# A change to a kernel

A Trainium2 kernel in raw Bass. Each change is traced through the code before it is run; then its result is given, and at the end why.

## The inputs

From the reference program:

~~~python
D_MODEL = 1024
BATCH = 1
SEQ = 256
DEPTH = 1
HEAD_DIM = 64
RWKV_HEADS = 6
RWKV_W = RWKV_HEADS * HEAD_DIM
D_DECAY_LORA = 64
D_AAA_LORA = 64
D_GATE_LORA = 128
RWKV_SPLITS = (RWKV_W, RWKV_W, RWKV_W, D_DECAY_LORA, D_AAA_LORA, D_GATE_LORA)
RWKV_COLS = sum(RWKV_SPLITS)
GN_EPS = 64e-5
NSA_Q_HEADS = 6
NSA_KV_GROUPS = 2
NSA_Q_PER_KV = NSA_Q_HEADS // NSA_KV_GROUPS
NSA_W = NSA_Q_HEADS * HEAD_DIM
NSA_KV_W = NSA_KV_GROUPS * HEAD_DIM
NSA_N_BRANCH = 3
NSA_SPLITS = (NSA_W,) + (NSA_KV_W,) * 6 + (NSA_Q_HEADS * NSA_N_BRANCH,)
NSA_COLS = sum(NSA_SPLITS)
CMP_LEN = 32
CMP_STRIDE = 16
CMP_HIDDEN = 128
SEL_LEN = 64
SEL_TOPK = 16
WINDOW = 512
Q_BLOCK = 64
FORCED_BONUS = 1e3
NEG_INF = -1e30
S5_GROUPS = 16
S5_CH = 16
S5_W = S5_GROUPS * S5_CH
S5_STATE = 64
DT_MIN = 0.001
DT_MAX = 0.1
D_MIX = RWKV_W + NSA_W + S5_W
N_IN = RWKV_COLS + NSA_COLS + S5_W
D_FF = 2816
CONV_W = 3
PLE_DIM = 256
NORM_EPS = 1e-6
DEPTH_2 = 2
N_POOL_LAYERS = DEPTH_2 // 2
ATTN_BLOCK = 128
def setup_inputs(seed=0):
    out = dict(first_inputs(seed))
    for name, value in second_inputs(seed + 1).items():
        if name != "x":
            out[name + "_2"] = value
    return out
def setup_inputs(seed=0):
    import zlib
    import numpy as np
    out = dict(_drawn_inputs(seed))
    spreads = {}
    factors = {'post_mix_norm': 3.738,
     'pre_ffn_norm': 3.498,
     'post_ffn_norm': 4.765,
     'rw_k_k': 7.73,
     'rw_k_a': 4.228,
     'rw_gn_w': 4.828,
     'rw_gn_b': 4.522,
     'cmp_pe_k': 64.0,
     'cmp_pe_v': 8.0,
     's5_lam_re': 64.0,
     's5_lam_im': 25.6,
     's5_log_dt': 26.544,
     's5_b_re': 36.896,
     's5_b_im': 35.752,
     's5_c_re': 36.808,
     's5_c_im': 36.28,
     'conv_b': 3.578,
     'ple_norm': 8.0,
     'ada_b_2': 3.27,
     'norm1_g_2': 7.089,
     'norm2_g_2': 4.892,
     'pool_scale_2': 3.654,
     'kv_norm_g_2': 8.0,
     'kv_ada_b_2': 8.0,
     'ffn_conv_b_2': 8.0}
    for name, (base, spread) in spreads.items():
        noise = np.random.default_rng([zlib.crc32(name.encode()), seed]).standard_normal(out[name].shape)
        drawn = base * np.exp(spread * noise) if base else spread * noise
        out[name] = __import__('jax').numpy.asarray(drawn.astype(out[name].dtype))
    for name, factor in factors.items():
        out[name] = (out[name] * factor).astype(out[name].dtype)
    return out
~~~

## The kernel

This version passes the check below. Parts that the changes do not touch are left out, as marked.

~~~python
import math
from contextlib import ExitStack
import concourse.bass as bass
from concourse import mybir
F32 = mybir.dt.float32
F32R = mybir.dt.float32r
ALU = mybir.AluOpType
ACT = mybir.ActivationFunctionType
AX = mybir.AxisListType
P = 128
T = 256
D = 1024
KT = D // P
# ... lines 14 to 53 left out
def two_block_kernel(nc, a, out):
    ctx = ExitStack()
    with ctx:
        sems = {}
        def sem(name):
            if name not in sems:
                sems[name] = ctx.enter_context(nc.semaphore(name))
            return sems[name]
# ... lines 62 to 120 left out
        banks = ctx.enter_context(nc.psum_tensor("banks", [P, BANKS, 512], F32))
# ... lines 122 to 191 left out
        hn2_lo, hn2_hi = parts("hn2_lo", 14400, KT, T), parts("hn2_hi", 16448, KT, T)
# ... lines 193 to 267 left out
        split = set()
        for nm, w, n in (("out", w_out, 4), ("pin", a["pool_w_in_2"][0], 4), ("pout", a["pool_w_out_2"][0], 4),
                         ("pleg", a["w_ple_gate"][0], 4), ("kv", a["w_kv_2"], 24), ("dq", a["attn_w_q_2"][0], 12),
                         ("do", a["attn_w_o_2"][0], 4)):
            for i in range(n):
                chunk_src[nm, i] = k256(w, i)
                split.add((nm, i))
        ffn_up = [a["w_up"][0], a["ffn_w_up_2"][0], a["ffn_w_up_2"][1]]
        ffn_down = [a["w_down"][0], a["ffn_w_down_2"][0], a["ffn_w_down_2"][1]]
        for f in range(3):
            for i in range(11):
                for x, nm in enumerate(("ug", "uu")):
                    chunk_src[nm, f, i] = k256(ffn_up[f], 11 * x + i)
                    split.add((nm, f, i))
            for m in range(4):
                for i in range(3):
                    chunk_src["down", f, m, i] = k256(ffn_down[f], m, 8 * i, min(8 * i + 8, FT))
                    split.add(("down", f, m, i))
        chunk_no, split_no = {}, {}
        chunk_landed, chunk_used = {}, {}
        used_at = {}
        def chunk_flat(key):
            n = sum(src.shape[1] * src.shape[2] for src in chunk_src[key])
            s = chunk_no[key] % SLOTS
            if key in early:
                return ring[:, s, 0:n], ring_lo[:, s, 0:n], early_hi[:, early.index(key) % 2, 0:n]
            return (ring[:, s, 0:n], ring_lo[:, s, 0:n],
                    ring_hi[:, (3, 2, 0, 1)[split_no[key] % HI_SLOTS], 0:n] if key in split_no else None)
        def chunk_view(key):
            flat = chunk_flat(key)[0]
            if len(chunk_src[key]) > 1:
                n = chunk_src[key][0].shape[2]
                whole = shaped(flat, KT, 256 // n, n)
                return [whole[:, :, i, :] for i in range(256 // n)]
            return [shaped(flat, *chunk_src[key][0].shape[1:])]
        job_no = {}
        psum_ready = sem("psum_ready")
        bank_free = [sem(f"bank_free{b}") for b in range(BANKS)]
        bank_no = {}
        def bank_of(job):
            return banks[:, bank_no[job], :]
        NORM_ORDER = (0, 1, 2, 4, 3, 5, 6, 7, 8, 9)
        def rs_of(i):
            return rs[:, 4:8] if i == 4 else rs[:, 0:4]
        free_rank = {}
        def given_back(job):
            if job[0] in ("wd", "xs"):
                i = job[1]
                if i in (1, 3):
                    return (sem("h_ready"), KT) if i == 1 else (sem("x_split"), KT * 4)
                if i == 4:
                    return sem("eb_scaled"), KT
# ... lines 320 to 326 stand in the diff
            if job[0] == "uu" and job[1] > 0:
                return sem("act_split"), FT * job[1] + job[2] + 1
            if job[0] == "pg":
                return sem("h_ready"), 2 * KT + job[1] + 1
            if job[0] == "pp":
                return sem("x_split"), KT * 5 + job[1] + 1
            if job[0] == "dt":
                return sem("x_split"), KT * 9 + 2 * job[1] + 2
            if job[0] == "gw":
                return sem("x_split"), KT + 6 + job[1]
            return None
        def freed(job):
            return given_back(job) or (bank_free[bank_no[job]], free_rank[job])
        pieces = []
        for name, src in vecs:
            r, n, k = row0[name], src.shape[0], 0
            while k < n:
                m = min(n - k, P - (r + k) % P)
                pieces.append((r + k, m, src[k:k + m, :]))
                k += m
        soon = [x for x in pieces if x[0] + x[1] <= 3 * P]
        later = [x for x in pieces if x not in soon]
        straddling = [x for x in later if x[0] < 3 * P]
        assert row0["conv_w"] <= 3 * P and not straddling
        soon_total, later_total = 16 * len(soon), 16 * len(later) + 16
        def proj_share(i):
            return (3, 3, 3, 3, 2, 2, 2, 0)[i % 8]
        conv_base = [0, 2 * FT, 3 * FT]
        landed = [sem(f"slot_landed{s}") for s in range(SLOTS)]
        setup_in, small_in = sem("setup_in"), sem("small_in")
        block = ctx.enter_context(nc.Block())
        INV = [("L2", 0, 1, None, 4), ("N2", 1, 0, None, 5), ("L4", 5, 4, None, 6), ("Y1", 4, 7, 7, 8),
               ("T8", 6, 8, 8, 0), ("T8t", 0, None, None, 1), ("Ya", 2, 0, None, 4), ("T16", 1, 4, 0, 5),
               ("T16t", 5, None, None, 6), ("Yb", 3, 5, None, 7), ("T32", 6, 7, 5, 9)]
        def tmat(i):
            return KEEP[3] if i == 9 else TM[i]
        @block.tensor
        def _(pe):
            landed_count = [0] * SLOTS
            current = [None]
            ada_left = list(range(28))
            last_in, ranks, turn_of = {}, [0] * BANKS, [0]
            ADA_BANK = BANKS - 1
            def numbered(job, bank):
                job_no[job] = len(job_no)
                bank_no[job], last_in[bank] = bank, job
                if not given_back(job):
                    ranks[bank] += 1
                    free_rank[job] = ranks[bank]
                current[0] = job
            def emptied(bank):
                if bank in last_in:
                    pe.wait_ge(*freed(last_in[bank]))
            def opened(job):
                if turn_of[0] == ADA_BANK and 0 < len(ada_left) < 28:
                    turn_of[0] = 0
                bank = turn_of[0]
                turn_of[0] = (bank + 1) % BANKS
# ... lines 385 to 400 stand in the diff
                used_at[key] = job_no[current[0]]
                chunk_used[key] = (psum_ready, used_at[key] + 1)
                if key in split or key in early:
                    k, n = KT if key in early else chunk_src[key][0].shape[1], 0
                    n = chunk_flat(key)[0].shape[1] // k
                    return [shaped(part, k, n) for part in chunk_flat(key)[1:]]
                return chunk_view(key)
            def copied(job):
                pe.wait_ge(*freed(job))
            def mm(o, l, r, start=True, stop=True, **k):
                return nc.tensor.matmul(o, l, r, start=start, stop=stop, **k)
            def close(ins, jobs=1):
                ins.then_inc(psum_ready, jobs)
            def turn(job, pieces):
                b, off = opened(job), 0
                for src in pieces:
                    n, m = src.shape[0], src.shape[1]
                    last = nc.tensor.transpose(b[0:m, off:off + n], src, ident[0:n, 0:n])
                    off += n
                close(last)
            def tile(job, key, c0, rhs, part=0, kts=KT, m=P, first=None, n=T):
                b = opened(job)
                w = chunk(key)[part]
                for k in range(kts):
                    if first:
                        first(k)
                    l = w[:, k, c0:c0 + m]
                    last = mm(b[0:m, 0:n], l, rhs[:, k, :], start=(k == 0), stop=(k == kts - 1))
                close(last)
            def three_passes(o, w, x, start, stop):
                (w_lo, w_hi), (x_lo, x_hi) = w, x
                mm(o, w_hi, x_hi, start=start, stop=False)
                mm(o, w_hi, x_lo, start=False, stop=False)
                return mm(o, w_lo, x_hi, start=False, stop=stop)
            def split_tile(job, key, c0, x):
                b = opened(job)
                w = chunk(key)
                for k in range(KT):
                    last = three_passes(b[:, 0:T], [v[:, k, c0:c0 + P] for v in w], [v[:, k, :] for v in x],
                                        k == 0, k == KT - 1)
                close(last)
            def split_rows(job, outs, key, x):
                b = opened(job)
                w = chunk(key)
                for cols_, cut in outs:
                    for k in range(KT):
                        last = three_passes(b[:, cols_], [v[:, k, cut] for v in x], [v[:, k, :] for v in w],
                                            k == 0, k == KT - 1)
                close(last)
            def keep_warm(b, n):
                for _ in range(n):
                    mm(b[:, T:2 * T], zeros[:, 0:P], zeros[:, :], start=False, stop=False, skip_group_check=True)
            def first_tiles(rnd, jobs, x, ks=tuple(range(KT)), warm=9):
                low, high = x
                todo = []
                for job, key, c0 in jobs:
# ... lines 457 to 459 left out
                    todo.append((b[:, 0:T], [v[:, :, c0:c0 + P] for v in chunk(key)]))
                for n, k in enumerate(ks):
                    pe.wait_ge(sem("x_high"), KT * (rnd + 1) + n + 1)
# ... lines 463 to 465 left out
                for t, (b, (_, w_hi)) in enumerate(todo):
                    for n, k in enumerate(ks):
                        if t == 0:
                            pe.wait_ge(sem("x_split"), KT * (rnd + 1) + n + 1)
# ... lines 470 to 482 left out
            def spread(i, scratch=True):
                for x in range(3 if scratch else 0):
                    opened(("xs", i, x))
                b = opened(("wd", i))
# ... lines 487 to 492 left out
            def projection(rnd, name, key, x, ms=None, ks=tuple(range(KT))):
# ... lines 494 to 505 left out
                w = chunk(tiles[7][1])
# ... lines 507 to 518 left out
            def ada(n=1):
                for _ in range(n):
                    if ada_left:
# ... lines 522 to 527 left out
                        for k in range(KT):
                            key = ("ada", i, k // 4)
                            w = chunk(key)[0]
# ... lines 531 to 597 left out
            def compressed_hidden():
                b = opened(("cmq",))
                w1 = [chunk(("cmp", v))[0] for v in range(2)]
# ... lines 601 to 737 left out
            for s in range(2):
# ... lines 739 to 751 left out
                for k, (name, lw, rw, add, dst) in enumerate(INV):
# ... lines 753 to 786 left out
                    if 4 * s + r < 7:
                        b = opened(("H", s, r))
                        for c in range(3):
                            o = b[:, c * P:c * P + P]
                            mm(o, tok4[q, 1, c, :], AU[q, c, 1, :], stop=False)
                            last = mm(o, tok4[q, 2, c, :], tok4[q, 3, c, :], start=False)
                        close(last)
                    if 0 < 4 * s + r < 7:
                        b = opened(("E", s, r))
                        for c in range(3):
                            last = mm(b[:, c * P:c * P + P], AU[q, c, 0, :], tok4[q, 1, c, :])
                        close(last)
                for p in range(2):
                    copied(("Rb", s, p))
                    copied(("Rk", s, p))
                b = opened(("rt", s))
                for p in range(2):
                    for c in range(3):
                        last = mm(b[64 * p:64 * p + 64, c * P:c * P + P], AU[:, c, 0, p * HD:p * HD + HD],
                                  KEEP[1][:, p, c, :])
                close(last)
                for r in range(4):
                    q = 4 * s + r
                    if 0 < q < 7:
                        copied(("E", s, r))
                        copied(("H", 0, 0) if q == 1 else ("st", q - 1))
                        b = opened(("st", q))
                        for c in range(3):
                            o = b[:, c * P:c * P + P]
                            last = mm(o, EB[:, r, c, :], ST[:, q - 1, c, :])
                        close(last)
                b = opened(("ol", s))
                for c in range(3):
                    for p in range(2):
                        last = mm(b[64 * p:64 * p + 64, c * P:c * P + P], AU[:, c, 1, p * HD:p * HD + HD],
                                  KEEP[1][:, p, c, :], start=(c == 0), stop=False, skip_group_check=True)
                for c in range(3):
                    for p in range(2):
                        last = mm(b[64 * p:64 * p + 64, c * P:c * P + P], tok4[:, 3, c, p * HD:p * HD + HD],
                                  KEEP[2][:, p, c, :], start=False, stop=False, skip_group_check=True)
                copied(("st", 3 if s == 0 else 6))
                copied(("rt", s))
                for q in range(max(1, 4 * s), 4 * s + 4):
                    for c in range(3):
                        o = c * P + 32 * (q % 4)
                        last = mm(b[:, o:o + 32], ST[:, q - 1, c, :], W[9][:, c, 32 * q:32 * q + 32],
                                  start=False, stop=(q == 4 * s + 3), skip_group_check=True)
                close(last)
            ada(28)
            for s in range(2):
                copied(("ol", s))
# ... lines 838 to 843 stand in the diff
                pe.wait_ge(sem("gn_sq"), c + 1)
                for s in range(2):
                    o = 2 * (2 * c + s)
                    last = mm(b[:, o:o + 2], zs[:, 3 + c, s * P:s * P + P], head_mean[:, 0::HD])
            close(last)
            ple(1)
            gw_banks = [opened(("gw", c)) for c in range(3)]
            for i in range(2):
                copied(("glu", i))
            for c in range(3):
                copied(("oT", c))
            pe.wait_ge(sem("gn_rec"), 1)
            for c, b in enumerate(gw_banks):
                for s in range(2):
                    for p in range(2):
                        last = mm(b[p * HD:p * HD + HD, s * P:s * P + P],
                                  gn_small[:, 1, c, s, p:p + 1].broadcast_to([P, HD]), ident[:, :])
                close(last)
            projection(0, "out", "out", (hn_lo, hn_hi), (1, sqb), (3, 4, 5, 6, 7, 0, 1, 2))
            ple(2)
            spread(1)
            down_used = [0]
            def ffn(f, first, ms):
                tiles = [((nm, f, 2 * i + x), (nm, f, i), 128 * x) for i in range(FT // 2) for nm in ("ug", "uu")
                         for x in range(2)]
                first_tiles(first, tiles[:4], (hn_lo, hn_hi))
                for t in tiles[4:]:
                    split_tile(*t, (hn_lo, hn_hi))
                for m in range(4):
                    if f == 0 and m == 2:
                        b = opened(("ms", 4))
                        pe.wait_ge(sem("eb_sum"), 1)
                        for s in range(2):
                            last = mm(b[:, s:s + 1], hn[:, 0, s * P:s * P + P], ones_mean[:, 0:1], start=(s == 0),
                                      skip_group_check=True)
                        close(last)
                    if f == 0 and m == 3:
                        spread(4, False)
                    outs = [opened(("down", f, 2 * m + i)) for i in range(2)]
                    if m == 3:
                        current_job = current[0]
                        b_ms = opened(("ms", ms[0]))
                        current[0] = current_job
                    for c in range(3):
                        if m == 3 and c:
                            mean_square_of(ms[0], b_ms, ms[1], (0, 1, 2, 3) if c == 1 else (4, 5))
                        key = ("down", f, m, c)
                        w = chunk(key)
                        n = chunk_src[key][0].shape[1]
                        for i in range(2):
                            for k in range(n):
# ... lines 895 to 919 left out
            def grouped(gq):
                for i in range(2):
                    copied(("pi", 2 * gq + i))
                for s in range(2):
                    b = opened(("pv", gq, s))
                    w = chunk(("pgrp", 0))[0]
# ... lines 926 to 954 left out
            def projections(c):
# ... lines 956 to 961 left out
                for br in range(3):
                    for s in range(2):
                        b = opened(("dv", c, br, s))
                        w = chunk(("kv", 12 + 4 * br + c))
# ... lines 966 to 969 left out
                if c == 0:
                    pe.wait_ge(sem("x_split"), KT * 9)
                for br in range(3):
                    for i in range(2):
                        yield split_tile(("dq", c, br, i), ("dq", 4 * br + c), 128 * i, (hn2_lo, hn2_hi))
# ... lines 975 to 993 left out
                n = 3 * (s + 1)
                src = dsc[:, i % 2, 0:n * P]
                turn(("dp", i, 0), [src[:, k * P:k * P + P] for k in range(3)])
                if s:
                    turn(("dp", i, 1), [src[:, k * P:k * P + P] for k in range(3, 6)])
            def dil_values(i):
                hh, s = i // 2, i % 2
                for x in range(s + 1):
                    copied(("dp", i, x))
                if i % 8 == 0:
                    for br in range(3):
                        for x in range(2):
                            copied(("dv", i // 8, br, x))
                b = opened(("dy", i))
                n = 3 * (s + 1)
                for k in range(n):
                    br, kt = k // (s + 1), k % (s + 1)
                    c = HD * (hh % 4)
                    last = mm(b[:, 0:HD], dpt[:, i % 2, k, :], dv[:, i // 8 % 2, kt, br, c:c + HD], start=(k == 0), stop=(k == n - 1))
                close(last)
            for _ in projections(0):
                pass
            dil_scores(0)
            for i in range(32):
                if i < 31:
                    dil_scores(i + 1)
                if i > 0:
                    dil_values(i - 1)
                dil_turn(i)
                if i % 8 == 0:
                    coming = projections(i // 8 + 1) if i < 24 else iter(())
                for _ in range(proj_share(i)):
                    next(coming, None)
            dil_values(31)
            copied(("dy", 30))
            copied(("dy", 31))
            for j in range(4):
                turn(("dt", j), [dotok[:, s, (2 * j + k) * P:(2 * j + k + 1) * P] for k in range(2) for s in range(2)])
            projection(8, "dw", "do", (hn_lo, hn_hi), (8, hn2))
            ffn(2, 9, (9, hn))
            for s in range(2):
                for f in range(2):
                    for k in range(4):
                        if s == 0:
                            pe.wait_ge(sem("hn_ready"), 4 * f + k + 1)
                    turn(("fin", 2 * s + f), [hn[:, 4 * f + k, s * P:s * P + P] for k in range(4)])
        def taker(eng):
            def take(job):
                eng.wait_ge(psum_ready, job_no[job] + 1)
                return bank_of(job)
            return take
        def norm_slots(i):
# ... lines 1046 to 1052 stand in the diff
                eng.dma_start(stage[r % P:r % P + m, r // P, :], src).then_inc(signal, 16)
        def small_inputs(eng):
            eng.dma_start(lora_w[0:64, :], a["rw_w2"][0]).then_inc(small_in, 16)
            eng.dma_start(lora_w[64:128, :], a["rw_a2"][0]).then_inc(small_in, 16)
            eng.dma_start(g2_w, a["rw_g2"][0]).then_inc(small_in, 16)
            eng.dma_start(cw2[:, 0, :], a["cmp_w2_k"][0]).then_inc(small_in, 16)
            eng.dma_start(cw2[:, 1, :], a["cmp_w2_k"][0]).then_inc(small_in, 16)
            eng.dma_start(cw2[:, 2, :], a["cmp_w2_v"][0]).then_inc(small_in, 16)
            eng.dma_start(wglu, a["s5_w_glu"][0].rearrange("(k p) n -> p k n", p=P)).then_inc(small_in, 16)
            for ri, nm in enumerate(("s5_b_re", "s5_b_im")):
                eng.dma_start(bfull[:, ri], a[nm][0].rearrange("(j g) n c -> (g n) j c", g=2)).then_inc(small_in, 16)
            for ri, nm in enumerate(("s5_c_re", "s5_c_im")):
                for x in range(2):
                    eng.dma_start(cdup[:, ri, :, HD * x:HD * x + HD],
                                   a[nm][0].rearrange("(f g) c n -> (g c) f n", f=2)).then_inc(small_in, 16)
        @block.sync
        def _(sp):
            sp.dma_start(xtok, a["x"][0].rearrange("(s p) d -> p s d", p=P)).then_inc(setup_in, 16)
            sp.dma_start(ptok, a["p"][0, 0].rearrange("(s p) d -> p s d", p=P)).then_inc(setup_in, 16)
            sp.wait_ge(sem("stage_clear"), 2)
            stage_rows(sp, soon[0::2], sem("soon_in"))
            stage_rows(sp, later[0::2], sem("later_in"))
            order = sorted(chunk_no, key=chunk_no.get)
            for n, key in enumerate(order):
                if n >= SLOTS:
                    sp.wait_ge(*chunk_used[order[n - SLOTS]])
                if n == SLOTS:
                    small_inputs(sp)
                for dst, src in zip(chunk_view(key), chunk_src[key]):
                    sp.dma_start(dst, src).then_inc(landed[n % SLOTS], 16)
            for s in range(2):
                for f in range(2):
                    sp.wait_ge(*freed(("fin", 2 * s + f)))
                    sp.dma_start(out[0, s * P:s * P + P, 512 * f:512 * f + 512],
                                 outt[:, s, 512 * f:512 * f + 512]).then_inc(sem("out_done"), 16)
            sp.wait_ge(sem("out_done"), 64)
        @block.gpsimd
        def _(pool):
            led = Ledger(pool, sem("pool_own"))
            g = nc.gpsimd
            def keep_if(o, op, base, cm, pattern, fill=0.0, signal=None):
                led.settle()
                led.emit(g.affine_select(out=o, in_=o, compare_op=op, fill=fill, base=base, pattern=pattern,
                                         channel_multiplier=cm), signal)
            def on_blocks(o, size, nb, width):
                v = o if width == 1 else o.rearrange("p (b c) -> p b c", b=nb)
                pat = [[-size, nb]] + ([[0, width]] if width > 1 else [])
                neg = [[size, nb]] + ([[0, width]] if width > 1 else [])
                keep_if(v, ALU.is_ge, 0, 1, pat)
                keep_if(v, ALU.is_ge, size - 1, -1, neg)
            led.emit(g.memset(ident[:, :], 0.0), sem("ident_ready"))
# ... lines 1104 to 1151 left out
            while n < T:
# ... lines 1153 to 1155 left out
                for tab, (x, y), op in ((tabC, (tabC, tabS), ALU.subtract), (tabS, (tabS, tabC), ALU.add)):
# ... lines 1157 to 1173 left out
            def turned_in(j):
                w = s5w[:, j % 2]
                pool.wait_ge(*freed(("bu", j)))
                led.emit(g.tensor_tensor(w[:, 2, 0, :], w[:, 0, 0, :], w[:, 1, 1, :], ALU.add))
                led.emit(g.tensor_tensor(w[:, 2, 1, :], w[:, 0, 1, :], w[:, 1, 0, :], ALU.subtract), sem("s5_in"))
            turned_in(0)
            for j in range(8):
# ... lines 1181 to 1187 left out
                led.emit(g.tensor_tensor(w[:, 4, 1, :], w[:, 0, 1, :], w[:, 1, 0, :], ALU.add), sem("s5_states"))
# ... lines 1189 to 1204 left out
            def low_parts(keys):
                for key in keys:
                    raw, low, high = chunk_flat(key)
                    pool.wait_ge(sem("hi_ready"), split_no[key] + 1)
                    led.emit(g.tensor_tensor(low, raw, high.bitcast(F32), ALU.subtract), sem("lo_ready"))
            order = sorted(split_no, key=split_no.get)
# ... lines 1211 to 1217 left out
        def _(dve):
# ... lines 1219 to 1222 left out
            def modulation_before(job):
                while ada_jobs and job_no[ada_jobs[0]] < job_no[job]:
                    b = shaped(take0(ada_jobs.pop())[:, 0:112], 4, 28)
                    led.emit(v.tensor_tensor(mod[:, :].rearrange("p (i m) -> p m i", m=4), b,
                                             cols("ada_b", 112).rearrange("p (i m) -> p m i", m=4), ALU.add), *freed(("adc",)))
# ... lines 1228 to 1245 left out
            MUL, ADD, SUB = ALU.mult, ALU.add, ALU.subtract
            def low_part(n, low, x, high):
                dve.wait_ge(sem("x_high"), KT + n + 1)
                tt(low, x, high.bitcast(F32), SUB, sem("x_split"))
# ... lines 1250 to 1255 left out
            def norm_scale(i):
                placed(("ms", i))
                rec(rs_of(i)[:, 2:4], rs_of(i)[:, 0:2], sem("rs_small"))
                return take(("wd", i))[:, 0:T], norm_slots(i)
            def scaled_parts(i, gain, rnd, high, low, signal, shift=None, slots=None):
                wide, x = slots or norm_scale(i)
                n = len(x)
                for step in range(KT + n - 1):
                    if step < KT:
                        k = step
                        if k >= n:
                            dve.wait_ge(sem("x_split"), KT * (rnd + 1) + k - n + 1)
                        stt(x[k % n], h[:, k, :], gain(k), wide, MUL, MUL, signal)
                    if step >= n - 1:
                        k = step - n + 1
                        y = x[k % n]
                        dve.wait_ge(sem("x_high"), KT * (rnd + 1) + k + 1)
                        if shift is None:
                            tt(low[:, k, :], y, high[:, k, :].bitcast(F32), SUB, sem("x_split"))
                        else:
                            stt(low[:, k, :], y, mod[:, shift + k:shift + k + 1], high[:, k, :].bitcast(F32), ADD, SUB,
                                sem("x_split"))
                return wide, x
# ... lines 1279 to 1291 left out
            scaled_parts(0, lambda k: col("pre_mix", k), -1, hn_hi, hn_lo, sem("x_scaled"),
                         slots=(take(("wd", 0))[:, 0:T], norm_slots(0)))
# ... lines 1294 to 1555 left out
            for s in range(2):
# ... lines 1557 to 1572 left out
                for name, _l, _r, add, to in INV:
                    b = take((name, s, 0))
                    if add is None:
                        copy(tmat(to)[:, 0], three(b), *freed((name, s, 0)))
                    else:
                        tt(tmat(to)[:, 0], three(b), tmat(add)[:, 0], ADD, *freed((name, s, 0)))
                        b = take((name, s, 1))
                        tt(tmat(to)[:, 1], three(b), tmat(add)[:, 1], ADD, *freed((name, s, 1)))
# ... lines 1581 to 1627 left out
            def add_normed(i, gain, y):
                wide, x = norm_scale(i)
                scaled = []
                for k in range(KT + 1):
                    if k < KT:
                        if k >= 3:
                            dve.wait_ge(sem("h_ready"), k - 2)
                        stt(x[k % 3], y[:, k, :], col(gain, k), wide, MUL, MUL)
# ... lines 1636 to 1639 left out
            def add_normed_split(i, gain, y, rnd, high, low):
                wide, x = norm_scale(i)
                scaled = []
                for k in range(KT + 2):
                    if k < KT:
                        if k >= 3:
                            dve.wait_ge(sem("x_split"), KT * (rnd + 1) + k - 2)
                        stt(x[k % 3], y[:, k, :], col(gain, k), wide, MUL, MUL)
# ... lines 1648 to 1651 left out
                    if k >= 2:
                        dve.wait_ge(sem("h_copied"), k - 1)
                        tt(low[:, k - 2, :], x[(k - 2) % 3], high[:, k - 2, :].bitcast(F32), SUB, sem("x_split"))
            def ffn(f):
                W0, B0, n = (row0["conv_w"], row0["conv_b"], 44) if f == 0 else \
                    (row0["fconv_w"] + 66 * (f - 1), row0["fconv_b"] + 22 * (f - 1), 22)
                def in_psum(j):
                    return bank_of(("ug", f, j))[:, T:2 * T] if f == 0 else bank_of(("uu", f, j))[:, 0:T]
# ... lines 1660 to 1701 left out
            def modulated(i, n, rnd, low, high, shift, **k):
                return scaled_parts(i, lambda k: gsc[:, 8 * n + k:8 * n + k + 1], rnd, high, low, sem("x_scaled"), shift, **k)
# ... lines 1704 to 1715 left out
            for br, low in ((1, 3), (2, 15)):
                m = bdist[:, br, :, :]
                led.emit(v.tensor_scalar(m.bitcast(mybir.dt.int32), dint.bitcast(mybir.dt.int32), low, None,
                                         ALU.bitwise_and))
            settle()
            for br in (1, 2):
                m = bdist[:, br, :, :]
                ts(m, m.bitcast(mybir.dt.int32), 1.0, ALU.min, FAR, MUL)
            settle()
            for br in (1, 2):
                tt(bdist[:, br, :, :], bdist[:, br, :, :], dist[:, :, :], ALU.max)
            wide, _ = norm_scale(4)
            for k in range(KT):
                stt(eb[:, k, :], eb[:, k, :], col("ple_norm", k), wide, MUL, MUL, sem("eb_scaled"))
            add_normed_split(3, "post_ffn", yb, 2, hn_hi, hn_lo)
            dve.wait_ge(sem("h_copied"), KT)
            settle()
            gated = []
            for m in range(KT + 1):
                if m < KT:
                    dve.wait_ge(sem("pg_act"), m + 1)
                    g = bank_of(("pg", m))[:, 0:T]
                    stt(g, g, 1.0, eb[:, m, :], ADD, MUL)
                    gated.append((g, led.count["dve_own"]))
                if m:
                    g, n = gated[m - 1]
                    own_done(n)
                    stt(h[:, m - 1, :], g, 0.5, h[:, m - 1, :], MUL, ADD, sem("h_ready"))
            modulated(5, 0, 3, hn_lo, hn_hi, 0)
            def grouped(gq):
                b = take(("pv", gq, 1))
                copy(pv[:, 1, gq * T:gq * T + T], b[:, 0:T], *freed(("pv", gq, 1)))
            def pooled(m):
                dve.wait_ge(sem("pp_scaled"), m + 1)
                low_part(32 + m, eT_lo[:, m, :], bank_of(("pp", m))[:, T:2 * T], eT_hi[:, m, :])
            grouped(0)
            grouped(1)
            for m in range(4):
                pooled(m)
            grouped(2)
            pooled(4)
            pooled(5)
            grouped(3)
            pooled(6)
            pooled(7)
            for m in range(8):
                b = take(("po", m))
                stt(h[:, m, :], b[:, 0:T], mc(0, 2, m), h[:, m, :], MUL, ADD, *freed(("po", m)))
            settle()
            modulated(6, 1, 5, hn_lo, hn_hi, 24)
# ... lines 1766 to 1772 stand in the diff
                nk = P * (s + 1)
                if i >= 2:
                    dve.wait_ge(psum_ready, job_no["dp", i - 2, s] + 1)
                for job, brs in (("da", (0, 1)), ("db", (2,))):
                    b = take((job, i))
                    for br in brs:
                        last = br != 0
                        o = T * (br % 2)
                        stt(dsc[:, u, br * nk:br * nk + nk], bdist[:, br, s, 0:nk], -float(slopes48[16 * br + hh]),
                            b[:, o:o + nk], MUL, ADD, *(freed((job, i)) if last else (None, None)))
                settle()
                led.emit(v.tensor_reduce(dst[:, i % 4, 0:1], dsc[:, u, 0:3 * nk], AX.X, ALU.max, negate=True),
                         sem("dil_max"))
            def dil_out(i):
                hh, s, u = i // 2, i % 2, i % 2
                if s:
                    b = take(("dp", i, 1))
                    if i >= 2:
                        dve.wait_ge(psum_ready, job_no["dy", i - 2] + 1)
                    copy(dpt[:, u, 3:6, :], three(b), *freed(("dp", i, 1)))
                dve.wait_ge(sem("dil_probs"), i + 1)
                rec(dst[:, i % 4, 2:3], dst[:, i % 4, 1:2])
                settle()
                b = take(("dy", i))
                ts(dotok[:, s, HD * hh:HD * hh + HD], b[:, 0:HD], dst[:, i % 4, 2:3], MUL,
                   signal=freed(("dy", i))[0], value=freed(("dy", i))[1])
            dil_bias(0)
            for i in range(32):
                if i < 31:
                    dil_bias(i + 1)
                dil_out(i)
            for m in range(8):
                dve.wait_ge(sem("x_high"), KT * 9 + m // 2 * 2 + 2)
                low_part(64 + m, hn_lo[:, m, :], take(("dt", m // 2))[:, (m % 2) * T:(m % 2) * T + T], hn_hi[:, m, :])
            for m in range(8):
                b = take(("dw", m))
                stt(h[:, m, :], b[:, 0:T], mc(1, 2, m), h[:, m, :], MUL, ADD, *freed(("dw", m)))
            settle()
            modulated(8, 4, 9, hn_lo, hn_hi, 72)
            ffn(2)
            settle()
            wide, _ = norm_scale(9)
            for k in range(KT):
                stt(hn[:, k, :], h[:, k, :], col("final", k), wide, MUL, MUL, sem("hn_ready"))
            for s in range(2):
                b = take(("fin", 2 * s))
                copy(outt[:, s, 0:512], b, *freed(("fin", 2 * s)))
        @block.scalar
        def _(act_):
            led = Ledger(act_, sem("act_own"))
# ... lines 1823 to 1831 left out
            split_order = sorted(split_no, key=split_no.get)
# ... lines 1833 to 1863 left out
                af(x_hi, x, ACT.Identity, sem("x_high"), **k)
# ... lines 1865 to 1880 left out
            def high_parts(i, n, high, bias=lambda k: None, slots=None):
                x = slots or norm_slots(i)
                for k in range(KT):
                    act_.wait_ge(sem("x_scaled"), KT * n + k + 1)
# ... lines 1885 to 2016 left out
            for s in range(2):
# ... lines 2018 to 2021 left out
                for name, _l, _r, add, dst_ in INV:
                    if add is not None:
# ... lines 2024 to 2037 left out
            for c in range(3):
                af(zs[:, c, :], bank_of(("gm", c))[:, 0:T], ACT.Identity, *freed(("gm", c)))
# ... lines 2040 to 2045 left out
            for c in range(3):
                act_.wait_ge(sem("mix_rw"), c + 1)
                high_part(hn_hi[:, c, :], bank_of(("gw", c))[:, 0:T])
# ... lines 2049 to 2056 left out
            def modulate(i, n, high, sh, slots=None):
                high_parts(i, n, high, lambda k: mod[:, sh + k:sh + k + 1], slots)
            def ffn(f):
# ... lines 2060 to 2068 left out
                def gated(j):
                    reach(("uu", f, j))
                    t = ct[:, j % 2, 0, :]
                    if f == 0:
                        act_.wait_ge(sem("conv_done"), j + 1)
                        af(bank_of(("ug", f, j))[:, T:2 * T], t, ACT.Gelu_apprx_tanh, sem("gate_act"))
# ... lines 2075 to 2094 left out
            ffn(0)
            act_.wait_ge(psum_ready, job_no["uu", 0, FT - 1] + 1)
            for k in range(0, KT, 2):
                af(hn[:, k:k + 2, :], eb[:, k:k + 2, :], ACT.Square, sem("eb_squares"))
            out_squares([("down", 0, m) for m in range(4)], yb)
            root(4)
            out_squares([("down", 0, m) for m in range(4, 8)], yb, 4)
            root(3)
            x = norm_slots(3)
            for k in range(KT):
                act_.wait_ge(sem("h_ready"), 8 + k + 1)
                high_part(hn_hi[:, k, :], x[k % 3])
                af(h[:, k, :], x[k % 3], ACT.Identity, sem("h_copied"))
            for m in range(8):
                b = take(("pg", m))
                af(b[:, 0:T], b[:, 0:T], ACT.Tanh, sem("pg_act"), scale=0.5)
            squares(hn, h_at(2))
            root(5)
            modulate(5, 2, hn_hi, 0)
            def pool_in(m):
                b = take(("pi", m))
                af(pu[:, m, :], b[:, 0:T], ACT.Identity, *freed(("pi", m)))
            def grouped(gq):
                b = take(("pv", gq, 0))
                af(pv[:, 0, gq * T:gq * T + T], b[:, 0:T], ACT.Identity, *freed(("pv", gq, 0)))
            def pooled(m):
                b = take(("pp", m))
                high_part(eT_hi[:, m, :], b[:, 0:T], scale=col("pool_scale", m))
                af(b[:, T:2 * T], b[:, 0:T], ACT.Identity, sem("pp_scaled"), scale=col("pool_scale", m))
            for m in range(5):
                pool_in(m)
            grouped(0)
            pool_in(5)
            grouped(1)
            for m in (0, 1):
                pooled(m)
            pool_in(6)
            for m in (2, 3):
                pooled(m)
            grouped(2)
            pool_in(7)
            for m in (4, 5):
                pooled(m)
            grouped(3)
            for m in (6, 7):
                pooled(m)
            squares(hn, lambda k: gone(("po", k)))
            root(6)
            modulate(6, 3, hn_hi, 24)
            ffn(1)
            squares(hn, lambda k: gone(("down", 1, k)))
# ... lines 2146 to 2152 stand in the diff
                    for i in range(2):
                        b = take(("dk", c, br, i))
                        yield af(dk[:, u, 2 * br + i, :], b[:, 0:T], ACT.Identity, *freed(("dk", c, br, i)))
                for br in range(3):
                    for s in range(2):
                        b = take(("dv", c, br, s))
                        yield af(dv[:, u, s, br, :], b[:, 0:T], ACT.Identity, *freed(("dv", c, br, s)))
                for br in range(3):
                    for i in range(2):
                        b = take(("dq", c, br, i))
                        yield af(dq[:, u, 2 * br + i, :], b[:, 0:T], ACT.Identity, *freed(("dq", c, br, i)),
                                 scale=0.125)
            for _ in projected(0):
                pass
            def dil_exp(i):
                s, u = i % 2, i % 2
                n = 3 * P * (s + 1)
                reach(("db", i))
                act_.wait_ge(sem("dil_max"), i + 1)
                af(dsc[:, u, 0:n], dsc[:, u, 0:n], ACT.Exp, sem("dil_probs"), bias=dst[:, i % 4, 0:1],
                   accum_out=dst[:, i % 4, 1:2])
            dil_exp(0)
            for i in range(32):
                b = take(("dp", i, 0))
                if i >= 2:
                    act_.wait_ge(psum_ready, job_no["dy", i - 2] + 1)
                af(dpt[:, i % 2, 0:3, :], shaped(b[:, 0:384], 3, P), ACT.Identity, *freed(("dp", i, 0)))
                if i < 31:
                    dil_exp(i + 1)
                if i % 8 == 0:
                    coming = projected(i // 8 + 1) if i < 24 else iter(())
                for _ in range(proj_share(i)):
                    next(coming, None)
            for j in range(4):
                b = take(("dt", j))
                for k in range(2):
                    high_part(hn_hi[:, 2 * j + k, :], b[:, k * T:k * T + T])
            squares(hn2, lambda k: gone(("dw", k)))
            root(8)
            modulate(8, 6, hn_hi, 72)
            ffn(2)
            squares(hn, lambda k: gone(("down", 2, k)))
            root(9)
            for s in range(2):
                b = take(("fin", 2 * s + 1))
                af(outt[:, s, 512:1024], b, ACT.Identity, *freed(("fin", 2 * s + 1)))
_INS = ['x', 'p', 'pre_mix_norm', 'post_mix_norm', 'pre_ffn_norm', 'post_ffn_norm', 'w_in', 'w_out', 'shift_mu',
        'rw_w0', 'rw_w2', 'rw_a0', 'rw_a2', 'rw_g2', 'rw_k_k', 'rw_k_a', 'rw_r_k', 'rw_gn_w', 'rw_gn_b', 'cmp_pe_k',
        'cmp_pe_v', 'cmp_w1_k', 'cmp_w2_k', 'cmp_w1_v', 'cmp_w2_v', 's5_lam_re', 's5_lam_im', 's5_log_dt', 's5_b_re',
        's5_b_im', 's5_c_re', 's5_c_im', 's5_d', 's5_w_glu', 'w_up', 'conv_w', 'conv_b', 'w_down', 'w_ple', 'ple_norm',
# ... lines 2203 to 2220 left out
~~~

## The check

Each version is built for the chip and then run in the instruction-level simulator with its race detector on. The run must end, and the outputs must be finite and agree with the reference within bounds. A version can fail by a data race, a semaphore race, a deadlock, NaN or inf, wrong values, a read of memory that it has not written, or a refusal by the build. The simulator fills memory that was never written with NaN and refuses most reads of bytes that still belong to an earlier tile.

## Change 1, to the kernel above

~~~diff
--- before.py
+++ after.py
@@ -320,7 +320,7 @@
                 if i == 9:
                     return sem("hn_ready"), KT
                 if i == 7:
-                    return sem("x_split"), KT * (9 if job[0] == "wd" else 8)
+                    return sem("x_split"), KT * (8 if job == ("xs", 7, 0) else 9)
                 return sem("x_split"), KT * {0: 1, 2: 3, 5: 5, 6: 7, 8: 11}[i]
             if job[0] == "ug" and job[1] == 0:
                 return sem("act_split"), job[2] + 1
@@ -385,16 +385,22 @@
                 emptied(bank)
                 numbered(job, bank)
                 return banks[:, bank, :]
-            def chunk(key):
+            begun = set()
+            def in_turn(key):
                 if key not in chunk_no:
                     slot = len(chunk_no) % SLOTS
                     chunk_no[key] = len(chunk_no)
                     landed_count[slot] += 16 * len(chunk_src[key])
                     chunk_landed[key] = (landed[slot], landed_count[slot])
+                    if key in split:
+                        split_no[key] = len(split_no)
+            def chunk(key):
+                if key not in begun:
+                    in_turn(key)
+                    begun.add(key)
                     if key in early:
                         pe.wait_ge(sem("early_lo"), early.index(key) + 1)
                     elif key in split:
-                        split_no[key] = len(split_no)
                         pe.wait_ge(sem("lo_ready"), split_no[key] + 1)
                     else:
                         pe.wait_ge(*chunk_landed[key])
@@ -838,6 +844,8 @@
             for c in range(3):
                 b = opened(("gm", c))
                 close(mm(b[:, 0:T], head_center[:, :], zs[:, c, :]))
+            for i in range(4):
+                in_turn(("out", i))
             ple(0)
             b = opened(("gv",))
             for c in range(3):
@@ -1046,7 +1054,7 @@
             if ("xs", i, 0) not in job_no:
                 return []
             return [bank_of(("xs", i, x))[:, 0:T] for x in range(3)]
-        second_slot = [bank_of(("wd", 7))[:, T:2 * T]]
+        second_slots = [bank_of(("xs", 7, x))[:, 0:T] for x in (1, 2)]
         SMALL = 16 * 13
         def stage_rows(eng, some, signal):
             for r, m, src in some:
@@ -1766,7 +1774,8 @@
             ffn(1)
             settle()
             wide, _ = modulated(7, 2, 6, hn_lo, hn_hi, 96)
-            modulated(7, 3, 7, hn2_lo, hn2_hi, 48, slots=(wide, second_slot))
+            dve.wait_ge(sem("x_split"), KT * 8)
+            modulated(7, 3, 7, hn2_lo, hn2_hi, 48, slots=(wide, second_slots))
             slopes48 = dilated_slopes(48)
             def dil_bias(i):
                 hh, s, u = i // 2, i % 2, i % 2
@@ -2146,7 +2155,7 @@
             root(7)
             modulate(7, 4, hn_hi, 96)
             reach(("dk", 0, 2, 0))
-            modulate(7, 5, hn2_hi, 48, second_slot)
+            modulate(7, 5, hn2_hi, 48, second_slots)
             def projected(c):
                 u = c % 2
                 for br in range(3):
~~~

### Trace

1. The hunks, in order.
- `given_back`, i == 7: only `("xs",7,0)` keeps `x_split` 64 (KT*8); `("xs",7,1)`, `("xs",7,2)` and `("wd",7)` are released at 72.
- `chunk` is split: `in_turn` assigns `chunk_no`, ring slot, `landed_count`, `split_no`; `chunk` keeps the PE wait, guarded by `begun`.
- `in_turn(("out", i))`, i = 0..3, before `ple(0)`: the four "out" chunks move ahead in the order of `ring`, `ring_lo`, `landed`.
- `second_slot` (columns 256:512 of the `("wd",7)` bank) becomes `second_slots`, columns 0:256 of the banks of `("xs",7,1)` and `("xs",7,2)`.
- DVE: new `dve.wait_ge(sem("x_split"), KT * 8)`; the second `modulated(7, ...)` has n = 2.
- ScalarE: the second `modulate(7, 5, ...)` reads `second_slots`.

2. The split of `chunk`. For keys not pre-numbered, `in_turn` then the wait gives the same numbers as before. For "out", `in_turn` inside `chunk` is a no-op and the wait `lo_ready >= split_no + 1` is still emitted at first use, because `begun` is separate from `chunk_no`. "out" is the first split family, and `ple` chunks are either unsplit or follow it in `sorted(split_no, ...)`; producers on ScalarE and GpSimd read that sorted order. `used_at` and `chunk_used` are still set at each use. The refactor closes.

3. The new DMA order. With N the next number, out0..3 get N..N+3, and any chunk first used by `ple(0)` or `ple(1)` gets N+4 onward. SP: `if n >= SLOTS: sp.wait_ge(*chunk_used[order[n - SLOTS]])`. Question: does a ple chunk's load wait on the use of an "out" chunk? PE uses "out" in `projection(0, "out", ...)`, after `ple(0)` and `ple(1)`. With j new ple chunks, the last has number N+3+j and waits on order[N+3+j-SLOTS]; this is an "out" chunk when SLOTS <= 3+j, which is a cycle: PE in `ple` waits `landed`, SP waits `psum_ready` of a later job. For SLOTS > 3+j it waits on a chunk used before `gm`, and there is no cycle. SLOTS and the body of `ple` are left out. The printed tuple `(3, 2, 0, 1)[split_no[key] % HI_SLOTS]` bounds HI_SLOTS at 4 and says nothing of SLOTS. No cycle can be shown from the printed lines.

4. Overwrite of a slot. A later chunk n waits `chunk_used` of the last occupant of n % SLOTS, taken from the same sorted order, and `chunk` sets `used_at` to the last job that called it. Slot tenancy stays consistent under any numbering. `ring_lo[:, s]` is written after `hi_ready`, which follows the landing in slot s, hence after the earlier tenant's use. The hi/lo parts of "out" can now be made earlier in time; the places where ScalarE and GpSimd issue them, and whether `ring_hi` aliases RWKV buffers, are left out. The body of `reach` and the callers of `low_parts` are not printed either.

5. `x_split` counts around norm 7. First `modulated(7,2,6,...)`: rnd 6, base KT*7 = 56, increments 57..64. Second, rnd 7: base 64, increments 65..72. These agree with `pe.wait_ge(sem("x_split"), KT * 9)` before the dq tiles and with the release values 64 and 72.

6. First pass, n = 3: slots x[0..2] are the three xs banks; k = 0..7 write slots 0,1,2,0,1,2,0,1. Last readers: xs0 by low k=6 (63), xs1 by k=7 (64), xs2 by k=5 (62). Each low waits `x_high >= 56+k+1`, so ScalarE's read of that slot has finished. Release of xs0 at 64 is thus safe, and the second pass does not touch xs0.

7. Second pass, n = 2, steps 0..8. Step 0: `stt(x[0]...)` writes xs1 with no wait of its own (k < n). Hazard: the low of k=7 of the first pass reads xs1. The new wait `x_split >= 64` closes it, and through `x_high >= 64` also ScalarE's last read. Step 1: write xs2 (last read at 62, covered by the same wait); then wait `x_high >= 65`, low 0 gives 65. Step 2: k=2 waits `64+2-2+1 = 65`, writes xs1; wait `x_high >= 66`, low 1 reads xs2, 66. Step 5: k=5 waits 68 (low 3, xs2), writes xs2; low 4 reads xs1, 69. Step 7: k=7 waits 70; low 6, 71. Step 8: low 7, 72. Every overwrite waits on the low two trips back, which is already issued.

8. Bank sharing between DVE and ScalarE. The Trainium skill, "PSUM — Partial Sum Buffer", states that two engines on one bank and quadrant collide, reads included. DVE writes slot k%2, ScalarE reads it after `x_scaled >= 40+k+1`, DVE reads it after `x_high`, and rewrites after `x_split`. While ScalarE reads xs1, DVE touches xs2 and `wide` in the wd bank, which ScalarE no longer reads in this pass. The slot index in `high_parts` is left out; it already served lists of length 1 and 3. Each `stt` write has one PSUM input (`wide`), each low one (`y`); the `stt` outputs are fp32. Both banks are written by DVE before any read.

9. Bank turns and deadlock. `spread(7)` opens xs0, xs1, xs2, wd in consecutive banks b..b+3. The PSUM page gives eight banks; the value of BANKS is left out. With eight, four jobs take b+4..b+7, the fifth takes xs0 at 64, the sixth needs xs1, now at 72 instead of 64. Question: does 72 depend on that sixth job? ScalarE runs `reach(("dk", 0, 2, 0))` before the second `modulate`. The dk order is br then i: (0,0),(0,1),(1,0),(1,1),(2,0), so dk(0,2,0) is the fifth dk job and lands in xs0's bank, released at 64, which the first pass reaches alone. The sixth, dk(0,2,1), waits 72.

10. What `reach` waits for is left out. By the uses (`reach(("uu", f, j))`, `reach(("db", i))`), it brings split work up to that job. The chunk for dk(0,2,1) is the same chunk as for dk(0,2,0) by the pattern `128 * i`. If `first_tiles` opened both banks before closing dk(0,2,0), and `reach` waited on its `psum_ready`, a cycle would form; the ffn call uses four tiles for `first_tiles`, and lines 956 to 961 are left out. With four there, dk(0,2,0) is a lone `split_tile` and closes without 72. ScalarE then runs the second `modulate`, DVE reaches 72, PE continues. The fifth-job count coincides with the single bank kept at 64.

11. Semaphore counts. No increment is added or removed. The new wait at 64 is on increments by DVE itself in this stretch; the releases at 72 are met only by low 7, after which no access to xs1, xs2 or wd remains.

12. Weighing. The printed lines show no certain fault. Possible ones, in order met: the ring cycle of step 3 if SLOTS is too small (deadlock), an earlier write of the "out" parts over live memory (step 4), the bank cycle of step 10. All rest on unprinted lines. The riskiest new access is the step-0 write into xs1, closed by `dve.wait_ge(sem("x_split"), KT * 8)`; the PE's reuse is closed by the release at KT*9. The forecast is a pass, with deadlock as the main alternative.

Verdict before the run: it passes the check (chance of passing: 66 in 100).

### Result

The version passed the check. It also gave the right result on a Trainium2 chip.

## Why change 1 passed

A near version failed with a data race:

~~~text
PsumBankConflict: PSUM bank conflict (core 0): DVE READ(banks) and the earlier Activation READ(banks) both use PSUM bank 3, partitions 0-31, and nothing orders them: the earlier instruction is Activation instruction #557 and engine DVE is only synchronized with Activation instructions through #556.
Prior Instruction I-17021 : ACT Activation wait:S[x_scaled]>=42 out=[dt.float32r@hn2_hi_set+256:[[2048, 128], [1, 256]]] in=[dt.float32@banks_set+1792:[[4096, 128], [1, 256]], dt.float32@mod_set+49:[[112, 128], [1, 1]], 1, 0] func=ActivationFunctionType.Identity  update:S[x_high]++1
[cut]
~~~

From that version to this one:

~~~diff
--- before.py
+++ after.py
@@ -321,5 +321,5 @@
                     return sem("hn_ready"), KT
                 if i == 7:
-                    return sem("x_split"), KT * (8 if job in (("xs", 7, 0), ("xs", 7, 1)) else 9)
+                    return sem("x_split"), KT * (8 if job == ("xs", 7, 0) else 9)
                 return sem("x_split"), KT * {0: 1, 2: 3, 5: 5, 6: 7, 8: 11}[i]
             if job[0] == "ug" and job[1] == 0:
@@ -1054,6 +1054,6 @@
             if ("xs", i, 0) not in job_no:
                 return []
-            return [bank_of(("xs", i, x))[:, 0:T] for x in range(2 if i == 7 else 3)]
-        second_slots = [bank_of(("xs", 7, 2))[:, 0:T], bank_of(("wd", 7))[:, T:2 * T]]
+            return [bank_of(("xs", i, x))[:, 0:T] for x in range(3)]
+        second_slots = [bank_of(("xs", 7, x))[:, 0:T] for x in (1, 2)]
         SMALL = 16 * 13
         def stage_rows(eng, some, signal):
@@ -1775,4 +1775,5 @@
             settle()
             wide, _ = modulated(7, 2, 6, hn_lo, hn_hi, 96)
+            dve.wait_ge(sem("x_split"), KT * 8)
             modulated(7, 3, 7, hn2_lo, hn2_hi, 48, slots=(wide, second_slots))
             slopes48 = dilated_slopes(48)
~~~

The weakest place is the second scaled pass of norm 7 with two slots in flight. At step k DVE runs `stt(x[k % n], h[:, k, :], gain(k), wide, ...)`, reading `wide` in the `("wd", 7)` bank, while ScalarE may still read slot k-1. The deciding rule is in the Trainium skill, "PSUM — Partial Sum Buffer": two engines on one bank and quadrant collide, reads against reads and disjoint columns included. The message agrees with it.

The near version put slot 1 at `bank_of(("wd", 7))[:, T:2 * T]`. I-17021 waits `x_scaled>=42` (KT*5+1+1, so k=1) and reads `banks_set+1792`, that is bank 3, column 256: that slot. The DVE reader is cut from the message; it is likely the k=2 `stt` reading `wide`, which waits only for `x_split` 65, hence `x_high` 65, while k=1 posts 66.

The old single `second_slot` lay in that bank too; with n = 1 each `stt` waited on the previous low, so the engines alternated.

This version uses `bank_of(("xs", 7, x))` for x in (1, 2), so ScalarE does not read the wd bank in this pass. In this version, reusing these slots rests on `dve.wait_ge(sem("x_split"), KT * 8)` and their release at KT*9; removing either is not run.

The trace in hindsight. The forecast was right. Step 8 decided it: it applied the bank rule and found that ScalarE no longer reads the wd bank; steps 7 and 11 closed the slot reuse, and the `x_split` counts 57..72 recount correctly.

Step 3 is not shown by the printed lines, rather than false, in "waits on a chunk used before `gm`, and there is no cycle": for SLOTS > 3+j it waits on a chunk numbered before the "out" chunks, which `ple` may use again later; its last use is not printed.

Steps 3, 4, 9 and 10 rested on left-out lines (SLOTS, `ple`, BANKS, `reach`); step 10 guessed four first tiles. The pass settles, for this run, the ring cycle, the early "out" parts and the bank cycle; `[4096, 128]` in the message confirms eight banks.

To carry over. When a DVE-to-ScalarE pipeline through PSUM gains a slot, list every bank each engine touches while they overlap, shared inputs such as `wide` included; disjoint columns of one bank do not separate two engines.
